# Ordering of PSUM bank reuse around the expert-pair loop (gate-row copies, state products, expert products) in a fused mLSTM/HGRN2/MoE step kernel

A Trainium2 kernel in raw Bass, reviewed for correctness before it was run.

## The reference

~~~python
import math
import jax, jax.numpy as jnp
from jax import lax
import numpy as np
D_MODEL = 1024
BATCH = 1
SEQ = 256
DEPTH = 1
DEC_BATCH = 8
DEC_SEQ = 4
PAST_LEN = 2048
PAGE_SIZE = 128
D_PLE = 256
MIX_A = D_MODEL // 2
MIX_B = D_MODEL - MIX_A
H_A = 4
DV_A = MIX_A // H_A
DK_A = DV_A // 2
H_B = 4
DV_B = MIX_B // H_B
DK_B = DV_B
N_EXPERTS = 32
TOP_K = 4
D_FF = D_MODEL
SWIGLU_LIMIT = 7.0
SWIGLU_ALPHA = 1.702
CHUNK = 64
EXPERT_BLOCK = 128
LN_EPS = 1e-5
NORM_EPS = 1e-6
LB_FLOOR = 1e-20
DEEPNORM_ALPHA = (2 * DEPTH) ** 0.25
DEEPNORM_BETA = (8 * DEPTH) ** -0.25
SPLIT_SIZES = (H_A * DK_A, H_A * DK_A, MIX_A, MIX_A, H_A, H_A, H_B * DK_B, H_B * DK_B, MIX_B, MIX_B)
N_IN = sum(SPLIT_SIZES)
SPLIT_POINTS = tuple(int(s) for s in np.cumsum(SPLIT_SIZES)[:-1])
kernel_name = 'mlstm_hgrn2_moe_deepnorm_step'
def _layernorm(x, g, b):
    xf = x.astype(jnp.float32)
    mu = jnp.mean(xf, axis=-1, keepdims=True)
    var = jnp.mean(jnp.square(xf - mu), axis=-1, keepdims=True)
    y = (xf - mu) * lax.rsqrt(var + LN_EPS) * g.astype(jnp.float32) + b.astype(jnp.float32)
    return y.astype(x.dtype)
def _head_rmsnorm(h, g):
    H, Dv = h.shape[-2:]
    h = h * lax.rsqrt(jnp.mean(jnp.square(h), axis=-1, keepdims=True) + NORM_EPS)
    return h * g.astype(jnp.float32).reshape(H, Dv)
def _chunk_len(T):
    return CHUNK if T % CHUNK == 0 else T
def _to_chunks(a, L):
    B, T = a.shape[:2]
    return jnp.swapaxes(a.reshape((B, T // L, L) + a.shape[2:]), 0, 1)
def _from_chunks(a):
    nc, B, L = a.shape[:3]
    return jnp.swapaxes(a, 0, 1).reshape((B, nc * L) + a.shape[3:])
def _masked_exp(log_v, mask):
    return jnp.where(mask, jnp.exp(jnp.where(mask, log_v, 0.0)), 0.0)
def _mlstm_scan(q, k, v, i_log, f_log, C0, n0, m0):
    T = q.shape[1]
    L = _chunk_len(T)
    causal = jnp.tril(jnp.ones((L, L), dtype=bool))[None, :, :, None]
    def step(carry, xs):
        C, n, m = carry
        qc, kc, vc, ic, fc = xs
        b = jnp.cumsum(fc, axis=1)
        m_t = jnp.maximum(b + m[:, None], b + lax.cummax(ic - b, axis=1))
        inter = jnp.exp(b + m[:, None] - m_t)
        log_d = b[:, :, None] - b[:, None, :] + ic[:, None, :] - m_t[:, :, None]
        d = _masked_exp(log_d, causal)
        s = jnp.einsum('bthd,bshd->btsh', qc, kc) * d
        num = jnp.einsum('btsh,bshv->bthv', s, vc) + inter[..., None] * jnp.einsum('bthd,bhdv->bthv', qc, C)
        den = jnp.sum(s, axis=2) + inter * jnp.einsum('bthd,bhd->bth', qc, n)
        h = num / jnp.maximum(jnp.abs(den), jnp.exp(-m_t))[..., None]
        m_new = m_t[:, -1]
        w = jnp.exp(b[:, -1:] - b + ic - m_new[:, None])
        decay = jnp.exp(b[:, -1] + m - m_new)
        C = decay[..., None, None] * C + jnp.einsum('bsh,bshd,bshv->bhdv', w, kc, vc)
        n = decay[..., None] * n + jnp.einsum('bsh,bshd->bhd', w, kc)
        return (C, n, m_new), h
    xs = tuple(_to_chunks(a, L) for a in (q, k, v, i_log, f_log))
    (C, n, m), h = lax.scan(step, (C0, n0, m0), xs)
    return _from_chunks(h), C, n, m
def _hgrn2_scan(q, k, v, f_log, S0):
    T = q.shape[1]
    L = _chunk_len(T)
    causal = jnp.tril(jnp.ones((L, L), dtype=bool))[None, :, :, None, None]
    def step(S, xs):
        qc, kc, vc, fc = xs
        g = jnp.cumsum(fc, axis=1)
        dec = _masked_exp(g[:, :, None] - g[:, None, :], causal)
        a = jnp.sum(qc[:, :, None] * kc[:, None] * dec, axis=-1)
        o = jnp.einsum('btsh,bshv->bthv', a, vc) + jnp.einsum('bthd,bhdv->bthv', qc * jnp.exp(g), S)
        g_last = g[:, -1]
        S = jnp.exp(g_last)[..., None] * S + jnp.einsum('bshd,bshv->bhdv', kc * jnp.exp(g_last[:, None] - g), vc)
        return S, o
    xs = tuple(_to_chunks(a, L) for a in (q, k, v, f_log))
    S, o = lax.scan(step, S0, xs)
    return _from_chunks(o), S
def _mixer(x, C0, n0, m0, S0, w_in_l, ig_bias_l, fg_bias_l, norm_a_l, lb_l, norm_b_l, w_out_l):
    B, T, _ = x.shape
    f32 = jnp.float32
    proj = jnp.einsum('btd,dn->btn', x, w_in_l).astype(f32)
    qa, ka, va, oa, ia, fa, qb, fb, ib, gb = jnp.split(proj, SPLIT_POINTS, axis=-1)
    qa = qa.reshape(B, T, H_A, DK_A)
    ka = ka.reshape(B, T, H_A, DK_A) * (DK_A ** -0.5)
    va = va.reshape(B, T, H_A, DV_A)
    i_log = ia + ig_bias_l.astype(f32)
    f_log = jax.nn.log_sigmoid(fa + fg_bias_l.astype(f32))
    h_a, C, n, m = _mlstm_scan(qa, ka, va, i_log, f_log, C0.astype(f32), n0.astype(f32), m0.astype(f32))
    h_a = jax.nn.sigmoid(oa) * _head_rmsnorm(h_a, norm_a_l).reshape(B, T, MIX_A)
    lb = lb_l.reshape(H_B, DK_B)
    zf = fb.reshape(B, T, H_B, DK_B)
    f_log_b = jnp.logaddexp(jnp.log(jnp.maximum(lb, LB_FLOOR)), jnp.log1p(-lb) + jax.nn.log_sigmoid(zf))
    k_b = (1.0 - lb) * jax.nn.sigmoid(-zf)
    q_b = jax.nn.silu(qb).reshape(B, T, H_B, DK_B)
    v_b = ib.reshape(B, T, H_B, DV_B)
    o_b, S = _hgrn2_scan(q_b, k_b, v_b, f_log_b, S0.astype(f32))
    h_b = jax.nn.silu(gb) * _head_rmsnorm(o_b, norm_b_l).reshape(B, T, MIX_B)
    h = jnp.concatenate([h_a, h_b], axis=-1).astype(x.dtype)
    return h @ w_out_l, C, n, m, S
def _moe(x, w_router_l, b_router_l, wg, bg, wu, bu, wd, bd):
    B, T, D = x.shape
    n_tok = B * T
    xt = x.reshape(n_tok, D)
    logits = (xt @ w_router_l + b_router_l).astype(jnp.float32)
    top_v, top_i = lax.top_k(logits, TOP_K)
    gates = jax.nn.softmax(top_v, axis=-1)
    n_assign = n_tok * TOP_K
    e_flat = top_i.reshape(-1)
    order = jnp.argsort(e_flat)
    e_sorted = e_flat[order]
    tok_sorted = (order // TOP_K).astype(jnp.int32)
    gate_sorted = gates.reshape(-1)[order]
    counts = jnp.bincount(e_flat, length=N_EXPERTS)
    padded = (counts + EXPERT_BLOCK - 1) // EXPERT_BLOCK * EXPERT_BLOCK
    start = jnp.cumsum(counts) - counts
    pend = jnp.cumsum(padded)
    pstart = pend - padded
    dest = pstart[e_sorted] + jnp.arange(n_assign) - start[e_sorted]
    n_rows = -(-n_assign // EXPERT_BLOCK) * EXPERT_BLOCK + N_EXPERTS * EXPERT_BLOCK
    n_blocks = n_rows // EXPERT_BLOCK
    row_tok = jnp.zeros((n_rows,), jnp.int32).at[dest].set(tok_sorted)
    row_gate = jnp.zeros((n_rows,), jnp.float32).at[dest].set(gate_sorted)
    block_e = jnp.clip(jnp.searchsorted(pend, jnp.arange(n_blocks) * EXPERT_BLOCK, side='right'), 0, N_EXPERTS - 1)
    xin = xt[row_tok].reshape(n_blocks, EXPERT_BLOCK, D)
    def expert_block(args):
        xb, e = args
        gate = xb @ wg[e] + bg[e]
        up = xb @ wu[e] + bu[e]
        gate = jnp.minimum(gate, SWIGLU_LIMIT)
        up = jnp.clip(up, -SWIGLU_LIMIT, SWIGLU_LIMIT)
        glu = gate * jax.nn.sigmoid(gate * SWIGLU_ALPHA)
        return ((up + 1.0) * glu) @ wd[e] + bd[e]
    y_rows = lax.map(expert_block, (xin, block_e)).reshape(n_rows, D)
    y = jax.ops.segment_sum(y_rows.astype(jnp.float32) * row_gate[:, None], row_tok, num_segments=n_tok)
    return y.reshape(B, T, D).astype(x.dtype)
def setup_inputs(seed: int = 0) -> dict:
    key = jax.random.key(seed)
    ks = jax.random.split(key, 32)
    f32 = jnp.float32
    def nrm(k, shape, scale=1.0):
        return scale * jax.random.normal(k, shape, f32)
    return {
        'x_prompt': nrm(ks[0], (BATCH, SEQ, D_MODEL)),
        'x_sample': nrm(ks[1], (DEC_BATCH, DEC_SEQ, D_MODEL)),
        'state_mlstm_C': nrm(ks[2], (DEPTH, DEC_BATCH, H_A, DK_A, DV_A), 0.5),
        'state_mlstm_n': nrm(ks[3], (DEPTH, DEC_BATCH, H_A, DK_A), 0.5),
        'state_mlstm_m': nrm(ks[4], (DEPTH, DEC_BATCH, H_A)),
        'state_hgrn_S': nrm(ks[5], (DEPTH, DEC_BATCH, H_B, DK_B, DV_B), 0.5),
        'p_prompt': nrm(ks[6], (DEPTH, BATCH, SEQ, D_PLE)),
        'p_sample': nrm(ks[7], (DEPTH, DEC_BATCH, DEC_SEQ, D_PLE)),
        'ln_in_g': 1.0 + nrm(ks[8], (D_MODEL,), 0.02),
        'ln_in_b': nrm(ks[9], (D_MODEL,), 0.02),
        'w_in': nrm(ks[10], (DEPTH, D_MODEL, N_IN), D_MODEL ** -0.5),
        'mlstm_ig_bias': nrm(ks[11], (DEPTH, H_A), 0.1),
        'mlstm_fg_bias': jnp.linspace(3.0, 6.0, H_A, dtype=f32)[None, :] + nrm(ks[12], (DEPTH, H_A), 0.1),
        'mlstm_norm_g': 1.0 + nrm(ks[13], (DEPTH, MIX_A), 0.02),
        'hgrn_lb_logits': nrm(ks[14], (DEPTH, H_B * DK_B), 0.1),
        'hgrn_norm_g': 1.0 + nrm(ks[15], (DEPTH, MIX_B), 0.02),
        'w_out': nrm(ks[16], (DEPTH, D_MODEL, D_MODEL), DEEPNORM_BETA * D_MODEL ** -0.5),
        'ln1_g': 1.0 + nrm(ks[17], (DEPTH, D_MODEL), 0.02),
        'ln1_b': nrm(ks[18], (DEPTH, D_MODEL), 0.02),
        'w_router': nrm(ks[19], (DEPTH, D_MODEL, N_EXPERTS), D_MODEL ** -0.5),
        'b_router': nrm(ks[20], (DEPTH, N_EXPERTS), 0.01),
        'w_gate': nrm(ks[21], (DEPTH, N_EXPERTS, D_MODEL, D_FF), D_MODEL ** -0.5),
        'b_gate': nrm(ks[22], (DEPTH, N_EXPERTS, D_FF), 0.01),
        'w_up': nrm(ks[23], (DEPTH, N_EXPERTS, D_MODEL, D_FF), D_MODEL ** -0.5),
        'b_up': nrm(ks[24], (DEPTH, N_EXPERTS, D_FF), 0.01),
        'w_down': nrm(ks[25], (DEPTH, N_EXPERTS, D_FF, D_MODEL), DEEPNORM_BETA * D_FF ** -0.5),
        'b_down': nrm(ks[26], (DEPTH, N_EXPERTS, D_MODEL), 0.01),
        'w_ple_gate': nrm(ks[27], (DEPTH, D_MODEL, D_MODEL), D_MODEL ** -0.5),
        'w_ple_proj': nrm(ks[28], (DEPTH, D_PLE, D_MODEL), D_PLE ** -0.5),
        'ln2_g': 1.0 + nrm(ks[29], (DEPTH, D_MODEL), 0.02),
        'ln2_b': nrm(ks[30], (DEPTH, D_MODEL), 0.02),
    }
def reference(x_prompt, x_sample, state_mlstm_C, state_mlstm_n, state_mlstm_m, state_hgrn_S,
              p_prompt, p_sample, ln_in_g, ln_in_b, w_in, mlstm_ig_bias, mlstm_fg_bias,
              mlstm_norm_g, hgrn_lb_logits, hgrn_norm_g, w_out, ln1_g, ln1_b,
              w_router, b_router, w_gate, b_gate, w_up, b_up, w_down, b_down,
              w_ple_gate, w_ple_proj, ln2_g, ln2_b):
    f32 = jnp.float32
    lb_soft = jax.nn.softmax(hgrn_lb_logits.astype(f32), axis=0)
    lower_bounds = jnp.cumsum(lb_soft, axis=0) - lb_soft[0]
    def trunk(x, p, C_in, n_in, m_in, S_in):
        x = _layernorm(x, ln_in_g, ln_in_b)
        Cs, ns, ms, Ss = [], [], [], []
        for l in range(DEPTH):
            mix, C, n, m, S = _mixer(x, C_in[l], n_in[l], m_in[l], S_in[l], w_in[l], mlstm_ig_bias[l],
                                     mlstm_fg_bias[l], mlstm_norm_g[l], lower_bounds[l],
                                     hgrn_norm_g[l], w_out[l])
            x = _layernorm(DEEPNORM_ALPHA * x + mix, ln1_g[l], ln1_b[l])
            ple = jax.nn.sigmoid(x @ w_ple_gate[l]) * (p[l] @ w_ple_proj[l])
            ffn = _moe(x, w_router[l], b_router[l], w_gate[l], b_gate[l], w_up[l], b_up[l],
                       w_down[l], b_down[l])
            x = _layernorm(DEEPNORM_ALPHA * x + ffn + ple, ln2_g[l], ln2_b[l])
            Cs.append(C)
            ns.append(n)
            ms.append(m)
            Ss.append(S)
        return x, jnp.stack(Cs), jnp.stack(ns), jnp.stack(ms), jnp.stack(Ss)
    bp = x_prompt.shape[0]
    C_zero = jnp.zeros((DEPTH, bp, H_A, DK_A, DV_A), f32)
    n_zero = jnp.zeros((DEPTH, bp, H_A, DK_A), f32)
    m_zero = jnp.zeros((DEPTH, bp, H_A), f32)
    S_zero = jnp.zeros((DEPTH, bp, H_B, DK_B, DV_B), f32)
    y_prompt, C_p, n_p, m_p, S_p = trunk(x_prompt, p_prompt, C_zero, n_zero, m_zero, S_zero)
    y_sample, C_s, n_s, m_s, S_s = trunk(x_sample, p_sample, state_mlstm_C, state_mlstm_n,
                                         state_mlstm_m, state_hgrn_S)
    return (y_prompt, y_sample, C_p, n_p, m_p, S_p, C_s, n_s, m_s, S_s)
_drawn_inputs = setup_inputs
def setup_inputs(seed=0):
    import zlib
    import numpy as np
    out = dict(_drawn_inputs(seed))
    spreads = {}
    factors = {'mlstm_norm_g': 22.323,
     'hgrn_norm_g': 6.559,
     'b_router': 3.272,
     'b_gate': 24.919,
     'b_up': 36.112,
     'b_down': 8.0,
     'ln2_g': 8.433,
     'ln2_b': 8.03}
    for name, (base, spread) in spreads.items():
        noise = np.random.default_rng([zlib.crc32(name.encode()), seed]).standard_normal(out[name].shape)
        drawn = base * np.exp(spread * noise) if base else spread * noise
        out[name] = __import__('jax').numpy.asarray(drawn.astype(out[name].dtype))
    for name, factor in factors.items():
        out[name] = (out[name] * factor).astype(out[name].dtype)
    return out
~~~

## The kernel before

This version failed with a data race:

~~~text
PsumBankConflict: PSUM bank conflict (core 0): PE WRITE(ps) and the earlier Activation READ(ps) both use PSUM bank 7, partitions 0-31, and nothing orders them: the earlier instruction is Activation instruction #123 and engine PE is only synchronized with Activation instructions through #122. Two engines may not access one 2048-byte PSUM bank within the same 32-partition quadrant at the same time, reads included and whether or not their bytes overlap (here partitions 0-127 on Activation and 0-127 on PE): the bank is one single-ported RAM per partition and the hardware does not arbitrate. On trn2 the NEFF runs to completion and NRT reports TRAINIUM_NC_ERROR_TYPE_PSUM_COLLISION (NRT_EXEC_COMPLETED_WITH_ERR, code 1004), a colliding read can return corrupted data and a colliding Activation or DVE write is mostly dropped; measured for every pairing of a PE write, an Activation read or write and a DVE read or write in one block, clean across quadrants and across banks. Order the two with a semaphore wait, or put them on different banks. (neuron-cc's scheduler fences such pairs, in a pass concourse does not run; Tile serializes the accesses to each PSUM bank.)
Prior Instruction I-6867 : ACT Activation wait:S[gt_mm]>=1 out=[dt.float32@GT0_123_set:[[288, 128], [1, 288]]] in=[dt.float32@ps_set+3584:[[4096, 128], [1, 288]], 0, 1, 0] func=ActivationFunctionType.Copy  update:S[GT_ok]++1
[cut]
~~~

Parts that the change does not touch are left out, as marked.

~~~python
from contextlib import ExitStack
import numpy as np
import concourse.bass as bass
from concourse import mybir
F32 = mybir.dt.float32
BF16 = mybir.dt.bfloat16
I32 = mybir.dt.int32
U32 = mybir.dt.uint32
U8 = mybir.dt.uint8
ALU = mybir.AluOpType
ACT = mybir.ActivationFunctionType
AX_X = mybir.AxisListType.X
P = 128
D = 1024
KT = D // P
NP, NSEQ, TS = 256, 8, 4
NS = NSEQ * TS
NT = NP + NS
TILES = [(0, P), (P, P), (NP, NS)]
H = 4
DKA, DV = 64, 128
NE, TOPK = 32, 4
DPLE = 256
BLK = 64
NPAIR = NE // 2
NXP = (NT * TOPK - 1) // BLK // 2 + 1
NEXTRA = 2 * NXP
NBLK = NE + NEXTRA
CHUNKS = [BLK * c for c in range(1, -(-NT // BLK))]
ALPHA = 2.0 ** 0.25
LN_EPS, NORM_EPS, LB_FLOOR = 1e-5, 1e-6, 1e-20
STATE_PAIRS = 4
PLE_PAIR0 = 4
CB_BANKS = (0, 1, 6, 7, 4)
GATHERS = NPAIR - 2
LIMIT, SWIGLU_ALPHA = 7.0, 1.702
LEVELS = [1, 2, 4, 8, 16, 32, 64]
RING = 12
W_GROUPS = [2056, 1544, 2568, 0, 512, 3080, 1024]
IF_COL = 1536
IN_SLOTS = 4 * len(W_GROUPS)
OUT_SLOT0 = IN_SLOTS
PRE = OUT_SLOT0 + KT
PER = 6 * KT
CF_IDENT, CF_ONES, CF_TRI, CF_HEAD, CF_PMOD, CF_IOTA, CF_SEQ = 0, 128, 256, 384, 896, 1024, 1088
CF_W = 1096
# ... lines 47 to 71 left out
def trunk_step(nc, a, o):
# ... lines 73 to 81 left out
    with ExitStack() as ctx:
# ... lines 83 to 97 left out
        class Semaphores(dict):
            def __missing__(self, name):
                self[name] = ctx.enter_context(nc.semaphore(name))
                return self[name]
        S = Semaphores()
# ... lines 103 to 107 left out
        HT = xT
# ... lines 109 to 116 left out
        G = sb("G", [P, H, NT])
        KB, QB = sb("KB", [P, H, NT]), sb("QB", [P, H, NT])
        GB, OA = sb("GB", [P, H, NT]), sb("OA", [P, H, NT])
        QK = sb("QK", [P, 4, NT])
        T = [sb("T0", [P, H, NT])]
        EM = sb("EM", [P, H, NT])
        T += [sb(f"T{n}", [P, H, NT]) for n in (1, 2, 3)]
        V = sb("V", [P, 3, D])
# ... lines 125 to 168 left out
        VB = [view(b, 0, NSEQ * DV) for b in (T[1], T[2])]
# ... lines 170 to 180 left out
        GT = [over(f"GT{n}", [P, NT], "AB", 1152 * n, "AB") for n in range(3)]
        OH = over("OH", [P, 3, 4 * BLK], "AA", 3072, "AA")
        GW = over("GW", [P, 3, 2 * BLK], "AA", 0, "AA")
        ple_w = over("ple_w", [P, 10, P], "ln_g", 0, "ln_b")
        ple = over("ple", [P, NT], "ln_g", 5120, "ln_b")
        ps = ctx.enter_context(nc.psum_tensor("ps", [P, 8, 512], F32))
# ... lines 187 to 206 left out
        NLV = 2 + len(LEVELS)
        LVL_TILE = {12 + 2 * n: n for n in range(NLV)}
        NPROJ = 29
        rows_iota = cf[:, CF_IOTA:CF_IOTA + BLK]
        N_VB = 2 * H
        block = ctx.enter_context(nc.Block())
        @block.sync
        def _(sp):
# ... lines 215 to 233 left out
            def ple_load(c):
# ... lines 235 to 238 left out
                sp.dma_start(ple_w[:, KT:KT + 2, :], w_pp[:, :, c * P:(c + 1) * P]).then_inc(S["ple_w_in"], 16)
            for p in range(NPAIR):
                for w in range(3):
                    for k in range(KT):
# ... lines 243 to 246 left out
            def extra_weights(j, e):
                for n, (w, k, q) in enumerate((w, k, q) for w in range(3) for k in range(KT) for q in range(2)):
                    s = (PRE + n) % RING
                    sp.wait_ge(S["slots_used"], j * PER + (PRE + NPAIR * PER + n - RING + 1))
                    sp.dma_start(ring[:, s, :],
                                 w_ex[w][bass.ds(e[q], 1), k, :, :].rearrange("e p n -> p (e n)")
# ... lines 253 to 341 left out
        def _(pe):
# ... lines 343 to 495 left out
            def square_sums(sq, bank0, done):
                for n in range(3):
                    w = min(512, H * NT - n * 512)
                    last = mm(ps[:, bank0 + n, 0:w], ones, flat(sq)[:, n * 512:n * 512 + w], start=True, stop=True)
                last.then_inc(done, 1)
# ... lines 501 to 505 left out
                pe.wait_ge(S["rB_ok"], 1)
                for i, (t0, r) in enumerate(TILES):
                    for g in range(2):
                        last = nc.tensor.transpose(ps[0:r, 5 + i // 2, (2 * (i % 2) + g) * P:(2 * (i % 2) + g + 1) * P],
                                                   QK[:, 2 + g, t0:t0 + r], ident)
                last.then_inc(S["kat_mm"], 1)
            def transpose_keys_b():
                pe.wait_ge(S["kd_ok"], 1)
                pe.wait_ge(S["kat_ok"], 3)
                for i, (t0, r) in enumerate(TILES):
                    for h in range(H):
                        last = nc.tensor.transpose(ps[0:r, 5 + i, h * P:(h + 1) * P], T[0][:, h, t0:t0 + r], ident)
                last.then_inc(S["kbt_mm"], 1)
            for k in range(KT):
                if k == 0:
                    pe.wait_ge(S["mixed"], 1)
                if k == KT // 2:
                    transpose_keys_a()
                    pe.wait_ge(S["mixed"], 2)
                if k == KT - 2:
                    transpose_keys_b()
                slot_ready(OUT_SLOT0 + k)
                w = ring[:, (OUT_SLOT0 + k) % RING, :]
                for i, (t0, r) in enumerate(TILES):
                    for half in range(2):
                        last = mm(out_banks(i, half), HT[:, k, t0:t0 + r], w[:, half * 512:(half + 1) * 512],
                                  start=k == 0, stop=k == KT - 1)
                last.then_inc(S["slots_used"], 1)
            pe.wait_ge(S["kbt_ok"], 3)
            pe.wait_ge(S["old_ok"], 3)
            def state_done(last):
                last.then_inc(S["st_mm"], 1)
            def prompt_states():
                for h in range(H):
                    for i in range(2):
                        last = mm(ps[:, 5, h * DV:(h + 1) * DV], KBt[:, i, h * P:(h + 1) * P],
                                  V[:, i, 512 + h * DV:512 + (h + 1) * DV], start=i == 0, stop=i == 1)
                state_done(last)
                for h in range(H):
                    g, lo = h // 2, 64 * (h % 2)
                    for i in range(2):
                        mm(ps[lo:lo + 64, 6, g * DV:(g + 1) * DV], KAt[:, i, h * DKA:(h + 1) * DKA],
                           V[:, i, h * DV:(h + 1) * DV], start=i == 0, stop=i == 1)
                    for i in range(2):
                        mm(ps[lo:lo + 64, 6, 256 + g:257 + g], KAt[:, i, h * DKA:(h + 1) * DKA],
                           ones[:, 0:1], start=i == 0, stop=i == 1)
                mm(ps[:, 6, 320:320 + 2 * NSEQ], ident, n0[:, :, :].rearrange("p g b -> p (g b)"),
                   start=True, stop=False)
                for h in range(H):
                    g, lo = h // 2, 64 * (h % 2)
                    last = mm(ps[lo:lo + 64, 6, 320 + g * NSEQ:320 + (g + 1) * NSEQ],
                              KAt[0:NS, 2, h * DKA:(h + 1) * DKA], seq_of, start=False, stop=h >= 2)
                state_done(last)
            def sample_state(n):
                b0 = (5, 0, 6, 6, 6, 6)[n]
                b1 = b0 + 1
                if n >= 2:
                    pe.wait_ge(S["st_ok"], 2 + n - 1)
                heads = [n] if n < H else [2 * (n - H), 2 * (n - H) + 1]
                for q, bank in enumerate((b0, b1)):
                    old = S0[:, 4 * q:4 * q + 4, n, :] if n < H else C0[:, 4 * q:4 * q + 4, n - H, :]
                    last = mm(ps[:, bank, :], ident, old, start=True, stop=False)
                    for h in heads:
                        vb = h if n < H else H + h
                        pe.wait_ge(S["vb_ok"], vb + 1)
                        if n < H:
                            last = mm(ps[:, bank, :], KBt[0:NS, 2, h * P:(h + 1) * P],
                                      VB[vb % len(VB)][0:NS, q * 512:(q + 1) * 512], start=False, stop=True)
                        else:
                            lo = 64 * (h % 2)
                            last = mm(ps[lo:lo + 64, bank, :], KAt[0:NS, 2, h * DKA:(h + 1) * DKA],
                                      VB[vb % len(VB)][0:NS, q * 512:(q + 1) * 512], start=False, stop=True)
                last.then_inc(S["vb_used"], len(heads))
                pe.wait_ge(S["vb_used"], (heads[-1] if n < H else H + heads[-1]) + 1)
                pe.sem_inc(S["st_mm"], 1)
            def route(i):
                t0, r = TILES[i]
                pe.wait_ge(S["xT_ok"], 8 + 2 * i)
                if i == 0:
                    pe.wait_ge(S["router_in"], 32)
                if i == 2:
                    pe.wait_ge(S["logits_ok"], 1)
                for k in range(KT):
                    last = mm(ps[0:r, (4, 7, 4)[i], 0:NE], xT[:, k, t0:t0 + r], w_r[:, k, :],
                              start=k == 0, stop=k == KT - 1)
                last.then_inc(S["router_mm"], 1)
            def transpose_normed(i):
                pe.wait_ge(S["x_norm"], 4 + i)
                pe.wait_ge(S["r1_ok"], 6)
                transpose_x(i, 6, 2, x1)
            prompt_states()
            pe.wait_ge(S["st_ok"], 2)
            sample_state(0)
            transpose_normed(0)
            route(0)
            sample_state(1)
            transpose_normed(1)
            transpose_normed(2)
            route(1)
            route(2)
            pe.wait_ge(S["pick_ok"], 3)
            for i, (_, r) in enumerate(TILES):
                for j in range(i + 1):
                    rj = TILES[j][1]
                    mm(ps[:, 4, P + i * NE:P + (i + 1) * NE], (tri if j == i else ones)[0:rj, :], pick[0:rj, j, :],
                       start=j == 0, stop=j == i)
            for j, (_, r) in enumerate(TILES):
                last = mm(ps[:, 4, P + 3 * NE:P + 4 * NE], ones[0:r, :], pick[0:r, j, :], start=j == 0, stop=j == 2)
            last.then_inc(S["rank_mm"], 1)
            def gather(buf, k0, nk, bank, c0, w):
                for k in range(k0, k0 + nk):
                    for i, (_, r) in enumerate(TILES):
                        last = mm(ps[:, bank, (k - k0) * w:(k - k0 + 1) * w], x1[0:r, i, k * P:(k + 1) * P],
                                  OH[0:r, i, c0:c0 + w], start=i == 0, stop=i == 2)
                last.then_inc(S["rows_mm"], 1)
            def gates_to_rows(bank):
                for i, (t0, r) in enumerate(TILES):
                    last = nc.tensor.transpose(ps[:, bank, t0:t0 + r], GW[0:r, i, :], ident[0:r, 0:r])
                last.then_inc(S["gt_mm"], 1)
            def combine_unit(n, gt):
                i, halves = (n // 2, (n % 2,)) if n < 4 else (2, (0, 1))
                t0, r = TILES[i]
                for half in halves:
                    lo = 64 * half if n == 4 else 0
                    last = mm(ps[lo:lo + r, CB_BANKS[n], :], gt[:, t0:t0 + r], y_s[:, half * 512:(half + 1) * 512],
                              start=True, stop=True)
                last.then_inc(S["cb_mm"], 1)
            def ple_products(c):
                pe.wait_ge(S["ple_w_in"], 32 * (c + 1))
                for k in range(KT):
                    mm(ps[:, 6, 0:NT], ple_w[:, k, :], xT[:, k, :], start=k == 0, stop=k == KT - 1)
                for k in range(2):
                    last = mm(ps[:, 7, 0:NT], ple_w[:, KT + k, :], pT[:, k, :], start=k == 0, stop=k == 1)
                last.then_inc(S["ple_used"], 1)
            def ple_transposes(c):
                pe.wait_ge(S["ple_prod"], c + 1)
                for i, (t0, r) in enumerate(TILES):
                    last = nc.tensor.transpose(ps[0:r, 6, i * P:(i + 1) * P], ple[:, t0:t0 + r], ident)
                last.then_inc(S["ple_t"], 1)
            def products(p, first, bank0, lhs, w, sel_p, at_k, done):
                for half in range(2):
                    mm(ps[:, bank0 + half, :], sel_p[:, :, :].rearrange("p q s -> p (q s)"),
                       bias3[:, w, half * 512:(half + 1) * 512], start=True, stop=False)
                for k in range(KT):
                    slots = [(PRE + first + 2 * k + q) % RING for q in range(2)]
                    for q, s in enumerate(slots):
                        pe.wait_ge(slot_full[s], p * (16 * PER // RING) + 16 * ((PRE + first + 2 * k + q) // RING + 1))
                    for half in range(2):
                        for q, s in enumerate(slots):
                            last = mm(ps[64 * q:64 * q + 64, bank0 + half, :], lhs(k, q),
                                      ring[:, s, half * 512:(half + 1) * 512], start=False, stop=k == KT - 1)
                            if half == 1:
                                last.then_inc(S["slots_used"], 1)
                    if k in at_k:
                        at_k[k]()
                pe.wait_ge(S["slots_used"], p * PER + (PRE + first + 2 * KT))
                pe.sem_inc(done, 1)
            def x_cols(buf, c0):
                return lambda k, q: buf[:, k, c0 + 64 * q:c0 + 64 * q + 64]
            def h_transposes(p, half, bank):
                pe.wait_ge(S["h_ok"], p * 2 + (half + 1))
                for j in range(4):
                    c = (4 * half + j) * P
                    last = nc.tensor.transpose(ps[:, bank, j * P:(j + 1) * P], h_s[:, c:c + P], ident)
                last.then_inc(S["ht_mm"], 1)
            def transpose_p():
                pe.wait_ge(S["st_ok"], 8)
                pe.wait_ge(S["p_in"], 48)
                for i, (t0, r) in enumerate(TILES):
                    for g in range(2):
                        last = nc.tensor.transpose(ps[:, 6 + g, t0:t0 + r], p_in[0:r, i, g * P:(g + 1) * P], ident[0:r, 0:r])
                last.then_inc(S["pt_mm"], 1)
            pe.wait_ge(S["OH_ok"], 1)
            pe.wait_ge(S["st_ok"], 3)
            for n in range(2):
                gather(xTe[0], 4 * n, 4, 5 + n, 0, 128)
            pe.wait_ge(S["GW_ok"], 1)
            gates_to_rows(7)
            for p in range(NPAIR):
                tile = p - PLE_PAIR0 if 0 <= p - PLE_PAIR0 < KT else None
                at_g, at_u = {}, {}
                if p < STATE_PAIRS:
                    at_g[3] = lambda: sample_state(2 + p)
                if p == STATE_PAIRS - 1:
                    at_u[3] = transpose_p
                if tile is not None:
                    if tile == 0:
                        at_g[1] = lambda: pe.wait_ge(S["pT_ok"], 1)
                    at_g[3] = lambda: ple_products(tile)
                    at_u[3] = lambda: ple_transposes(tile)
                pe.wait_ge(S["xTe_ok"], (2, 4)[p] if p < 2 else 4 + 4 * (p // 2))
                pe.wait_ge(S["sel_ok"], p + 1)
                if p == 0:
                    pe.wait_ge(S["st_ok"], 4)
                lhs = x_cols(xTe[p // 2 % 2], 128 * (p % 2))
                products(p, 0, 0, lhs, 0, sel[p % 2], at_g, S["gate_mm"])
                if p >= 1:
                    pe.wait_ge(S["GT_ok"], min(p + 2, NPAIR))
                products(p, 2 * KT, 2, lhs, 1, sel[p % 2], at_u, S["up_mm"])
                if p >= 1:
                    pe.wait_ge(S["y_ok"], p)
                    pe.wait_ge(S["g_ok"], p + 1)
                    if p < STATE_PAIRS:
                        pe.wait_ge(S["st_ok"], 5 + p)
                    if p == STATE_PAIRS - 1:
                        pe.wait_ge(S["pT_ok"], 1)
                    if tile is not None:
                        pe.wait_ge(S["ple_added"], tile + 1)
                    for n in range(5):
                        combine_unit(n, GT[(p - 1) % 3])
                if p == 0:
                    pe.wait_ge(S["st_ok"], 5)
                    pe.wait_ge(S["GW_ok"], 2)
                    gates_to_rows(7)
                    gather(xTe[0], 0, 4, 4, 128, 128)
                    gather(xTe[0], 4, 4, 6, 128, 128)
                if p < GATHERS:
                    g, k0 = p // 2 + 1, 4 * (p % 2)
                    pe.wait_ge(S["OH_ok"], g + 1)
                    gather(xTe[g % 2], k0, 2, 5, 0, 256)
                    pe.wait_ge(S["u_ok"], 2 * p + 2)
                    gather(xTe[g % 2], k0 + 2, 2, 2, 0, 256)
                    pe.wait_ge(S["GW_ok"], p + 3)
                    gates_to_rows(3)
                if p >= 1:
                    pe.wait_ge(S["cb_added"], 5 * p)
                for half in range(2):
                    h_transposes(p, half, half)
                if p < GATHERS:
                    pe.wait_ge(S["xTe_ok"], 6 + 2 * p)
                pe.wait_ge(S["hTe_ok"], 2 * p + 2)
                products(p, 4 * KT, 4, lambda k, q: hTe[:, k, 64 * q:64 * q + 64], 2, sel[p % 2], {}, S["y_mm"])
            pe.wait_ge(S["y_ok"], NPAIR)
            for n in range(5):
                combine_unit(n, GT[(NPAIR - 1) % 3])
            extra = pe.value_load(n_exti[0:1, 0:1], min_val=0, max_val=NXP)
            with pe.If(extra > 0):
                with pe.Fori(0, NXP) as j:
                    with pe.If(extra > j):
                        p = j + NPAIR
                        pe.wait_ge(S["cb_added"], j * 5 + 5 * NPAIR)
                        pe.wait_ge(S["OH_ok"], j + (NPAIR // 2 + 1))
                        for n in range(2):
                            gather(xTe[0], 4 * n, 4, 5 + n, 0, 128)
                        pe.wait_ge(S["GW_ok"], j + (NPAIR + 1))
                        gates_to_rows(7)
                        pe.wait_ge(S["xTe_ok"], j * 2 + (2 * GATHERS + 6))
                        pe.wait_ge(S["sel_ok"], j + (NPAIR + 1))
                        products(p, 0, 0, x_cols(xTe[0], 0), 0, sel[0], {}, S["gate_mm"])
                        products(p, 2 * KT, 2, x_cols(xTe[0], 0), 1, sel[0], {}, S["up_mm"])
                        pe.wait_ge(S["g_ok"], j + (NPAIR + 1))
                        for half in range(2):
                            h_transposes(p, half, half)
                        pe.wait_ge(S["hTe_ok"], j * 2 + (2 * NPAIR + 2))
                        products(p, 4 * KT, 4, lambda k, q: hTe[:, k, 64 * q:64 * q + 64], 2, sel[0], {}, S["y_mm"])
                        pe.wait_ge(S["GT_ok"], j + (NPAIR + 1))
                        pe.wait_ge(S["y_ok"], j + (NPAIR + 1))
                        for n in range(5):
                            combine_unit(n, GT[0])
        @block.scalar
        def _(act):
            step = Steps(act, S["act_steps"])
            def f(out, in_, func, **kw):
                return nc.scalar.activation(out, in_, func, **kw)
            def norm_scale(i, n):
                act.wait_ge(S["ln_var"], n)
                r = TILES[i][1]
                step(f(mv[0:r, i, 2:3], mv[0:r, i, 1:2], ACT.Ln, bias=eps[0:r, 0:1]))
                f(mv[0:r, i, 3:4], mv[0:r, i, 2:3], ACT.Exp, scale=-0.5).then_inc(S["ln_rstd"], 1)
            def copy_xT(i, first, bank0):
                t0, r = TILES[i]
                for q in range(2):
                    act.wait_ge(S["xt_mm"], first + 2 * i + q + 1)
                    f(xT[:, 4 * q:4 * q + 4, t0:t0 + r], ps[:, bank0 + q, 0:4 * r].rearrange("p (k t) -> p k t", k=4),
                      ACT.Copy).then_inc(S["xT_ok"], 1)
            act.wait_ge(S["setup"], 1)
            for i in range(3):
                norm_scale(i, i + 1)
                if i:
                    copy_xT(i - 1, 0, 6)
            copy_xT(2, 0, 6)
            def copy_values(base, off):
                for i, (_, r) in enumerate(TILES):
                    act.wait_ge(S["vt_mm"], base + i + 1)
                    f(V[0:r, i, off:off + 512], ps[0:r, 6 + (base + i) % 2, :], ACT.Copy).then_inc(S["v_ok"], 1)
            dest = [(G, j) for j in range(4)] + [(QB, j) for j in range(4)] + [(T[3], j) for j in range(4)] + \
                   [(None, 0)] + [(QK, j) for j in range(4)] + [(va_T, j) for j in range(4)] + \
                   [(GB, j) for j in range(4)] + [(OA, j) for j in range(4)]
            def decays(n):
                w = T[n % 2][:, :, :] if n < NLV - 1 else T[n % 2][:, :, 0:NP]
                act.wait_ge(S["sub_ok"], n)
                step(f(w, w, ACT.Abs))
                f(w, w, ACT.Exp, scale=-1.0).then_inc(S["w_ok"], 1)
            for c, (buf, j) in enumerate(dest):
                act.wait_ge(S["proj_mm"], c + 1)
                if c == 8:
                    act.wait_ge(S["bias_ok"], 1)
                if c == 25:
                    act.wait_ge(S["g_ok"], 1)
                    act.wait_ge(S["rows_ok"], 1)
                if buf is None:
                    step(f(rows[:, 0, :], ps[0:H, c % 3, 0:NT], ACT.Copy))
                    f(rows[:, 1, :], ps[32:32 + H, c % 3, 0:NT], ACT.Copy).then_inc(S["proj_ok"], 1)
                else:
                    f(buf[:, j, :], ps[:, c % 3, 0:NT], ACT.Copy,
                      scale=DKA ** -0.5 if buf is QK and j >= 2 else 1.0).then_inc(S["proj_ok"], 1)
                if c == 4:
                    act.wait_ge(S["z_ok"], 1)
                    f(T[0][:, :, :], G[:, :, :], ACT.Exp, scale=-1.0).then_inc(S["e_ok"], 1)
                    act.wait_ge(S["lb_max"], 1)
                    f(lb[:, 1, :], lb[:, 1, :], ACT.Exp).then_inc(S["lb_exp"], 1)
                if c == 7:
                    act.wait_ge(S["proj_ok"], 8)
                    f(T[2][:, :, :], QB[:, :, :], ACT.Exp, scale=-1.0).then_inc(S["eq_ok"], 1)
                if c == 8:
                    act.wait_ge(S["f_ok"], 1)
                    f(G[:, :, :], G[:, :, :], ACT.Ln).then_inc(S["lnf_ok"], 1)
                if c == 12:
                    decays(1)
                if c == 13:
                    copy_values(0, 512)
                    act.wait_ge(S["f_rows"], 1)
                    step(f(rows[:, 2, :], rows[:, 1, :], ACT.Abs))
                    step(f(rows[:, 2, :], rows[:, 2, :], ACT.Exp, scale=-1.0))
                    f(rows[:, 2, :], rows[:, 2, :], ACT.Ln, bias=eps[0:H, 2:3]).then_inc(S["sp_rows"], 1)
                if c == 14:
                    decays(2)
                if c == 16:
                    decays(3)
                    act.wait_ge(S["m_rows"], 1)
                    step(f(rows[:, 2, :], rows[:, 2, :], ACT.Exp))
                    step(f(r_int[:, :], r_int[:, :], ACT.Exp))
                    f(rows[:, 1, :], rows[:, 3, :], ACT.Exp, scale=-1.0).then_inc(S["rows_ok"], 1)
                if c == 18:
                    decays(4)
                if c == 20:
                    decays(5)
                if c == 21:
                    copy_values(3, 0)
                if 22 <= c < 26:
                    act.wait_ge(S["rbc_mm"], c - 21)
                    f(EM[:, c - 22, :], ps[:, 7, 0:NT], ACT.Copy).then_inc(S["em_ok"], 1)
                if c == 22:
                    decays(6)
                if c == 24:
                    decays(7)
                if c == 26:
                    decays(8)
                    act.wait_ge(S["d_ok"], H)
                    step(f(AA[:, :, :, :], AA[:, :, :, :], ACT.Exp))
                    f(AAs[:, :, :], AAs[:, :, :], ACT.Exp).then_inc(S["d_exp"], 1)
                    step(f(qg[:, :, :], G[:, :, NP:NT], ACT.Exp))
                    f(decB[:, :, :], G[:, :, NP + TS - 1:NT:TS], ACT.Exp).then_inc(S["gexp"], 1)
            act.wait_ge(S["proj_ok"], NPROJ)
            act.wait_ge(S["lvl_ok"], NLV)
            f(T[2][:, :, :], GB[:, :, :], ACT.Sigmoid).then_inc(S["gates_sig"], 1)
            f(T[3][:, :, :], OA[:, :, :], ACT.Sigmoid).then_inc(S["gates_sig"], 1)
            act.wait_ge(S["hA_ok"], 1)
            f(T[2][:, :, :], EM[:, :, :], ACT.Square).then_inc(S["hA_sq"], 1)
            act.wait_ge(S["oB_mm"], 1)
            step(f(T[0][:, :, :], ps[:, 4:8, 0:NT], ACT.Copy))
            f(T[1][:, :, :], T[0][:, :, :], ACT.Square).then_inc(S["oB_sq"], 1)
            def inverse_rms(dst, bank0, done):
                sums = ps[:, bank0:bank0 + 3, :].rearrange("p b n -> p (b n)")[:, 0:H * NT]
                step(f(flat(dst), sums, ACT.Ln, scale=1.0 / DV, bias=eps[:, 1:2]))
                f(flat(dst), flat(dst), ACT.Exp, scale=-0.5).then_inc(done, 1)
            act.wait_ge(S["ssA_mm"], 1)
            inverse_rms(QB, 0, S["rA_ok"])
            act.wait_ge(S["ssB_mm"], 1)
            inverse_rms(T[1], 5, S["rB_ok"])
            act.wait_ge(S["mixed"], 2)
            for h in range(H):
                f(T[0][:, h, 0:NP], G[:, h, 0:NP], ACT.Exp, scale=-1.0, bias=G[:, h, NP - 1:NP]).then_inc(S["kd_exp"], 1)
            act.wait_ge(S["kd_sub"], 1)
            f(T[0][:, :, NP:NT], T[0][:, :, NP:NT], ACT.Exp).then_inc(S["kd_exp"], 1)
            act.wait_ge(S["kbt_mm"], 1)
            for i, (_, r) in enumerate(TILES):
                f(KBt[0:r, i, :], ps[0:r, 5 + i, :], ACT.Copy).then_inc(S["kbt_ok"], 1)
            def state_out(n):
                act.wait_ge(S["st_mm"], n + 1)
                if n == 0:
                    f(sp_s, ps[:, 5, :], ACT.Copy).then_inc(S["st_ok"], 1)
                elif n == 1:
                    step(f(cp_s, ps[:, 6, 0:256], ACT.Copy))
                    step(f(np_s[:, 0:2], ps[:, 6, 256:258], ACT.Copy))
                    f(np_s[:, 2:2 + 2 * NSEQ], ps[:, 6, 320:320 + 2 * NSEQ], ACT.Copy).then_inc(S["st_ok"], 1)
                else:
                    m = n - 2
# ... lines 894 to 918 left out
            def copy_gates(n, bank):
                act.wait_ge(S["gt_mm"], n + 1)
                f(GT[n % 3][:, :], ps[:, bank, 0:NT], ACT.Copy).then_inc(S["GT_ok"], 1)
            def swish(p):
                act.wait_ge(S["g_ok"], p + 1)
# ... lines 924 to 934 left out
            copy_gates(0, 7)
            for p in range(NPAIR):
                tile = p - PLE_PAIR0 if 0 <= p - PLE_PAIR0 < KT else None
                if p >= 1:
# ... lines 939 to 957 left out
                copy_h(p)
            copy_y(NPAIR - 1)
            extra = act.value_load(n_exti[0:1, 0:1], min_val=0, max_val=NXP)
            with act.If(extra > 0):
                with act.Fori(0, NXP) as j:
                    with act.If(extra > j):
                        p = j + NPAIR
                        for n in range(2):
                            act.wait_ge(S["rows_mm"], j * 2 + (2 * GATHERS + 5 + n))
                            f(xTe[0][:, 4 * n:4 * n + 4, 0:128], ps[:, 5 + n, :].rearrange("p (k s) -> p k s", k=4),
                              ACT.Copy).then_inc(S["xTe_ok"], 1)
                        act.wait_ge(S["gt_mm"], j + (NPAIR + 1))
                        f(GT[0][:, :], ps[:, 7, 0:NT], ACT.Copy).then_inc(S["GT_ok"], 1)
                        swish(p)
                        copy_h(p)
# ... lines 973 to 976 left out
        def _(dve):
# ... lines 978 to 1121 left out
            def gate_rows2():
                fl, ir, w, m, b, bm = (rows[:, q, :] for q in (1, 0, 2, 3, 4, 5))
                dve.wait_ge(S["sp_rows"], 1)
                step(stt(fl, fl, 0.0, w, ALU.min, ALU.subtract))
                step(nc.vector.tensor_tensor_scan(b, reset[0:H, 0, :], fl, 0.0, ALU.mult, ALU.add))
                step(nc.vector.tensor_copy(w, ir))
# ... lines 1128 to 1158 left out
            def score_decay(h):
                dve.wait_ge(S["rbc_mm"], h + 1)
                step(ts(AA[:, h, 0:2, :].rearrange("p i t -> p (i t)"), ps[:, 6, 0:NP], cols[:, 0, 0, h:h + 1], 0.0, ALU.add, ALU.min))
                step(ts(AA[:, h, 2, :], ps[:, 6, P:NP], cols[:, 1, 0, h:h + 1], 0.0, ALU.add, ALU.min))
                ts(AAs[:, h, :], ps[0:NS, 6, NP:NT], cols[0:NS, 2, 0, h:h + 1], 0.0, ALU.add, ALU.min).then_inc(S["d_ok"], 1)
                dve.wait_ge(S["d_ok"], h + 1)
            sub(1)
# ... lines 1166 to 1290 left out
            def gate_half(p):
                dve.wait_ge(S["gate_mm"], p + 1)
                ts(g_s[:, :], ps[:, 0:2, :].rearrange("p b n -> p (b n)"), LIMIT, None, ALU.min).then_inc(S["g_ok"], 1)
                dve.wait_ge(S["sg_ok"], p + 1)
                tt(g_s[:, :], g_s[:, :], h_s[:, :], ALU.mult).then_inc(S["gs_ok"], 1)
            def up_half(p):
                dve.wait_ge(S["up_mm"], p + 1)
                dve.wait_ge(S["gs_ok"], p + 1)
                for half in range(2):
                    c = slice(half * 512, (half + 1) * 512)
                    ts(h_s[:, c], ps[:, 2 + half, :], LIMIT, -LIMIT, ALU.min, ALU.max).then_inc(S["u_ok"], 1)
                    dve.wait_ge(S["u_ok"], p * 2 + (half + 1))
                    stt(h_s[:, c], h_s[:, c], 1.0, g_s[:, c], ALU.add, ALU.mult).then_inc(S["h_ok"], 1)
# ... lines 1304 to 1330 left out
            step(nc.vector.tensor_copy(blk_ci[:, :], blk_e[:, :]))
            step(ts(ext[:, 0, 0:NEXTRA], blk_e[:, NE:NBLK], float(NE - 1), None, ALU.min))
            step(nc.vector.tensor_copy(blk_ei[:, NE:NBLK], ext[:, 0, 0:NEXTRA]))
            step(ts(ext[:, 0, 0:NXP], iota[:, 0:NXP], 2.0, None, ALU.mult))
# ... lines 1335 to 1337 left out
            for i, (_, r) in enumerate(TILES):
                step(ts(xs[0:r, i, :], x1[0:r, i, :], ALPHA, None, ALU.mult))
            for p in range(NPAIR):
                tile = p - PLE_PAIR0 if 0 <= p - PLE_PAIR0 < KT else None
                if p == 0:
                    dve.wait_ge(S["gt_mm"], 1)
                    gate_matrix(1)
                if p >= 1:
                    dve.wait_ge(S["y_mm"], p)
                if p + 1 < NPAIR:
                    selector(p + 1, sel[(p + 1) % 2])
                if 1 <= p < GATHERS:
# ... lines 1350 to 1366 left out
                else:
                    add_shares(p - 1)
            add_shares(NPAIR - 1)
            extra = dve.value_load(n_exti[0:1, 0:1], min_val=0, max_val=NXP)
            with dve.If(extra > 0):
                with dve.Fori(0, NXP) as j:
                    with dve.If(extra > j):
                        dve.wait_ge(S["cb_added"], j * 5 + 5 * NPAIR)
                        for q in range(2):
                            e = dve.value_load(blk_ci[0:1, bass.ds(j * 2 + (NE + q), 1)], min_val=0, max_val=NE)
# ... lines 1377 to 1386 left out
                            if q == 1:
                                last.then_inc(S["GW_ok"], 1)
                        dve.wait_ge(S["GW_ok"], j + (NPAIR + 1))
                        dve.sem_inc(S["OH_ok"], 1)
                        tt(sel[0][:, :, :], cf[0:3 * NE, CF_PMOD:CF_PMOD + BLK].unsqueeze(1).to_broadcast([3 * NE, 2, BLK]),
                           blk_e[0:3 * NE, bass.ds(j * 2 + NE, 2)].unsqueeze(2).to_broadcast([3 * NE, 2, BLK]),
                           ALU.is_equal).then_inc(S["sel_ok"], 1)
                        gate_half(j + NPAIR)
                        up_half(j + NPAIR)
                        add_shares(j + NPAIR)
            dve.wait_ge(S["ln3_in"], 32)
            dve.wait_ge(S["cb_added"], extra * 5 + 5 * NPAIR)
            for i in range(3):
                norm_stats(i, 7 + i)
            for i in range(3):
                norm_apply(i, 7 + i)
_INS = ["x_prompt", "x_sample", "state_mlstm_C", "state_mlstm_n", "state_mlstm_m", "state_hgrn_S", "p_prompt",
# ... lines 1404 to 1406 left out
_OUTS = [(1, 256, 1024), (8, 4, 1024), (1, 1, 4, 64, 128), (1, 1, 4, 64), (1, 1, 4), (1, 1, 4, 128, 128),
         (1, 8, 4, 64, 128), (1, 8, 4, 64), (1, 8, 4), (1, 8, 4, 128, 128)]
def kernel(**inputs):
# ... lines 1410 to 1416 left out
    for name, value in given:
        v = _np.ascontiguousarray(value)
        arrays[f"in_{name}"] = v
        aps[name] = nc.dram_tensor(f"in_{name}", v.shape, _mybir.dt.from_np(v.dtype), kind="ExternalInput").ap()
    outs = [nc.dram_tensor(f"out_{n}", shape, _mybir.dt.float32, kind="ExternalOutput").ap()
# ... lines 1422 to 1426 left out
~~~

## The change

The change orders the tensor engine's expert-pair loop behind the scalar engine's evacuation of the first transposed gate matrix. On the first trip PE waits for `GT_ok` to reach 1 before starting the gate products. The wait before the up products becomes unconditional, with the value 1 on trip 0 and `min(p + 2, NPAIR)` on later trips. PSUM bank 7 can then pass from the gate transposes to the deferred state product without overlap.

~~~diff
--- before.py
+++ after.py
@@ -692,16 +692,17 @@
                     if tile == 0:
                         at_g[1] = lambda: pe.wait_ge(S["pT_ok"], 1)
                     at_g[3] = lambda: ple_products(tile)
                     at_u[3] = lambda: ple_transposes(tile)
+                if p == 0:
+                    pe.wait_ge(S["GT_ok"], 1)
                 pe.wait_ge(S["xTe_ok"], (2, 4)[p] if p < 2 else 4 + 4 * (p // 2))
                 pe.wait_ge(S["sel_ok"], p + 1)
                 if p == 0:
                     pe.wait_ge(S["st_ok"], 4)
                 lhs = x_cols(xTe[p // 2 % 2], 128 * (p % 2))
                 products(p, 0, 0, lhs, 0, sel[p % 2], at_g, S["gate_mm"])
-                if p >= 1:
-                    pe.wait_ge(S["GT_ok"], min(p + 2, NPAIR))
+                pe.wait_ge(S["GT_ok"], min(p + 2, NPAIR) if p >= 1 else 1)
                 products(p, 2 * KT, 2, lhs, 1, sel[p % 2], at_u, S["up_mm"])
                 if p >= 1:
                     pe.wait_ge(S["y_ok"], p)
                     pe.wait_ge(S["g_ok"], p + 1)
~~~

## The check

The check is the build for the chip, then a run in the instruction-level simulator with its race detector on. The run must end, and the outputs must be finite and agree with the reference within bounds. The ways it can end:

A. it passes
B. a data race: two accesses to the same memory (SBUF, PSUM or DRAM) that nothing orders, a PSUM bank conflict among them
C. a semaphore race: a wait that different increments can meet, or an increment or clear that is not ordered with a wait and can change what the wait sees
D. deadlock or hang: instructions wait on each other for ever, whether the build finds the cycle, the simulator stops, or the run times out
E. NaN or inf turns up in an output or on the way
F. wrong values: finite, but they differ from the reference by more than the check allows
G. a read of memory that was never written or still holds another tile's data, or an access out of bounds
H. the build refuses the kernel: no space, an operand or instruction that the hardware rules do not allow, or a check of the builder such as low-precision accumulation
I. the chip stops the program with an error

## The review, before the run

**The reported conflict.** `gates_to_rows(7)` runs before the loop and raises `gt_mm` to 1. ACT reads bank 7 in `copy_gates(0, 7)` and raises `GT_ok`. The next PE write to bank 7 is `sample_state(2)`, hung on `at_g[3]` at p = 0, whose banks are 6 and 7. The old waits reached ACT only through `xTe_ok >= 2`, which fits "through #122" with the copy as #123. The new `pe.wait_ge(S["GT_ok"], 1)` precedes `products(p, 0, 0, ...)`, so it covers #123. The second edit repeats the value 1 at p = 0 and leaves p >= 1 unchanged.

**Deadlock from the new wait.** `copy_gates(0, 7)` stands before ACT's pair loop and needs `gt_mm >= 1`, which PE raises before its own loop. No cycle is added.

**Bank 7 and bank 6 afterwards.**
- At p = 0, `gates_to_rows(7)` and the gather into bank 6 wait `st_ok >= 5`, so `sample_state(2)` has been evacuated.
- At p = 1, `sample_state(3)` writes bank 7 before the `GT_ok >= 3` wait. Its own wait is only `st_ok >= 4`. Safety rests on `xTe_ok >= 6` and `hTe_ok >= 2` at the end of trip 0. `copy_h(p)` closes ACT's trip, so `copy_gates(1, 7)` is covered if it lies in ACT's trip 0. That call is in the part left out. **This place deserves the least trust.**
- At p = 2 and 3, `cb_added >= 5*(p-1)` from the trip before frees banks 6 and 7. The combine itself waits `st_ok >= 5 + p`, and `pT_ok` at p = 3.
- For p = 4 to 11, the PLE products follow the same `cb_added` wait. `ple_prod` guards the transposes and `ple_added` guards the combine.

**Banks 0 and 1.** At p = 0, `st_ok >= 4` frees them from `sample_state(1)`. Afterwards `hTe_ok`, `g_ok >= p+1` and `cb_added >= 5*p` separate gate products, combine and h transposes.

**Banks 2 and 3.** The gather and `gates_to_rows(3)` follow `u_ok >= 2p+2`. The next up products follow `xTe_ok >= 6+2p` and `GT_ok >= p+2` in the new trip's numbering. At p = 14 and 15 the bound is 16, and copies n = 0..15 supply exactly 16.

**Banks 4 and 5.** Combine unit 4 and the gather wait `y_ok >= p`. The y products wait `cb_added >= 5p` and, while gathers run, `xTe_ok`. At p = 0, bank 4 held the ranks; `GW_ok >= 2` comes from DVE's pair loop, after any earlier DVE read of them.

**Counts.** `xTe_ok` is 2 before the loop, gains 2 extra at p = 0 and 2 per gather trip. That gives 6+2p and ends at 32, matching `4 + 4 * (p // 2)` at p = 14 and 15. `rows_mm` ends at 32 and the extra block waits for 33 and 34. `GW_ok` and `gt_mm` end at 16 and the extra block asks for 17. `cb_added` ends at 80.

**SBUF reuse.**
- `GT[(p+2)%3]` is the buffer the combine read in the same trip. `copy_gates(p+2)` waits for a `gt_mm` that PE raises after that combine.
- `sel` is rewritten only after `y_mm >= p`.
- `xTe` halves are refilled after their last reader in PE order.
- DVE's first rewrite of `GW` waits `gt_mm >= 1`. The later `GW` and `OH` rewrites are hidden.

**Accumulation.** Each product opens with a full-bank `start=True` bias matmul and adds into partition halves afterwards. By the Trainium skill's PSUM page, the clear covers the bank over the written quadrants, so no open group is erased. Unit 4 of the combine writes partitions 0–31 and 64–95, which are separate quadrants.

**Closures.** The lambdas over `p` and `tile` are called in the same trip.

**Shapes and numerics.** The edit adds only waits, so shapes, dtypes and values are untouched. The pair loop beyond the conflict was not exercised by the failed run, so hidden ACT order, `GW`/`OH` guards and aliased buffers remain the residual risk.

Chances: A 0.62, B 0.24, C 0.01, D 0.03, E 0.01, F 0.05, G 0.02, H 0.01, I 0.01.

Forecast: A

## The result

The version read memory that it had not written, or went out of bounds.

~~~text
RuntimeError: Attempt to read data for sbuf tensor g_s_119 (id: 76) accessed memory that's potentially conflicting with
  - OA_66 (line 91, 
~~~

## The repair

A later version passed the same check. Against the failing version:

~~~diff
--- before.py
+++ after.py
@@ -699,19 +699,19 @@
                 pe.wait_ge(S["sel_ok"], p + 1)
                 if p == 0:
                     pe.wait_ge(S["st_ok"], 4)
                 lhs = x_cols(xTe[p // 2 % 2], 128 * (p % 2))
                 products(p, 0, 0, lhs, 0, sel[p % 2], at_g, S["gate_mm"])
                 pe.wait_ge(S["GT_ok"], min(p + 2, NPAIR) if p >= 1 else 1)
                 products(p, 2 * KT, 2, lhs, 1, sel[p % 2], at_u, S["up_mm"])
                 if p >= 1:
                     pe.wait_ge(S["y_ok"], p)
-                    pe.wait_ge(S["g_ok"], p + 1)
+                    pe.wait_ge(S["gl_ok"], p + 1)
                     if p < STATE_PAIRS:
                         pe.wait_ge(S["st_ok"], 5 + p)
                     if p == STATE_PAIRS - 1:
                         pe.wait_ge(S["pT_ok"], 1)
                     if tile is not None:
                         pe.wait_ge(S["ple_added"], tile + 1)
                     for n in range(5):
                         combine_unit(n, GT[(p - 1) % 3])
                 if p == 0:
@@ -748,19 +748,19 @@
                         pe.wait_ge(S["OH_ok"], j + (NPAIR // 2 + 1))
                         for n in range(2):
                             gather(xTe[0], 4 * n, 4, 5 + n, 0, 128)
                         pe.wait_ge(S["GW_ok"], j + (NPAIR + 1))
                         gates_to_rows(7)
                         pe.wait_ge(S["xTe_ok"], j * 2 + (2 * GATHERS + 6))
                         pe.wait_ge(S["sel_ok"], j + (NPAIR + 1))
                         products(p, 0, 0, x_cols(xTe[0], 0), 0, sel[0], {}, S["gate_mm"])
                         products(p, 2 * KT, 2, x_cols(xTe[0], 0), 1, sel[0], {}, S["up_mm"])
-                        pe.wait_ge(S["g_ok"], j + (NPAIR + 1))
+                        pe.wait_ge(S["gl_ok"], j + (NPAIR + 1))
                         for half in range(2):
                             h_transposes(p, half, half)
                         pe.wait_ge(S["hTe_ok"], j * 2 + (2 * NPAIR + 2))
                         products(p, 4 * KT, 4, lambda k, q: hTe[:, k, 64 * q:64 * q + 64], 2, sel[0], {}, S["y_mm"])
                         pe.wait_ge(S["GT_ok"], j + (NPAIR + 1))
                         pe.wait_ge(S["y_ok"], j + (NPAIR + 1))
                         for n in range(5):
                             combine_unit(n, GT[0])
         @block.scalar
@@ -915,19 +915,19 @@
             def copy_rows(n, dst):
                 act.wait_ge(S["rows_mm"], n + 1)
                 f(dst, ps[:, copy_bank(n), :].rearrange("p (k s) -> p k s", k=dst.shape[1]), ACT.Copy).then_inc(S["xTe_ok"], 1)
             def copy_bank(n):
                 return (5, 6, 4, 6)[n] if n < 4 else (5, 2)[n % 2]
             def copy_gates(n, bank):
                 act.wait_ge(S["gt_mm"], n + 1)
                 f(GT[n % 3][:, :], ps[:, bank, 0:NT], ACT.Copy).then_inc(S["GT_ok"], 1)
             def swish(p):
-                act.wait_ge(S["g_ok"], p + 1)
+                act.wait_ge(S["gl_ok"], p + 1)
                 f(h_s[:, :], g_s[:, :], ACT.Sigmoid, scale=SWIGLU_ALPHA).then_inc(S["sg_ok"], 1)
             def copy_h(p):
                 for half in range(2):
                     act.wait_ge(S["ht_mm"], p * 2 + (half + 1))
                     f(hTe[:, 4 * half:4 * half + 4, :], ps[:, half, :].rearrange("p (j s) -> p j s", j=4),
                       ACT.Copy).then_inc(S["hTe_ok"], 1)
             def copy_y(p):
                 act.wait_ge(S["y_mm"], p + 1)
                 f(y_s[:, :], ps[:, 4:6, :].rearrange("p b n -> p (b n)"), ACT.Copy).then_inc(S["y_ok"], 1)
@@ -1285,19 +1285,19 @@
                     i, halves = (n // 2, (n % 2,)) if n < 4 else (2, (0, 1))
                     r = TILES[i][1]
                     for half in halves:
                         lo = 64 * half if n == 4 else 0
                         x = xs[0:r, i, half * 512:(half + 1) * 512]
                         last = tt(x, x, ps[lo:lo + r, CB_BANKS[n], :], ALU.add)
                     last.then_inc(S["cb_added"], 1)
             def gate_half(p):
                 dve.wait_ge(S["gate_mm"], p + 1)
-                ts(g_s[:, :], ps[:, 0:2, :].rearrange("p b n -> p (b n)"), LIMIT, None, ALU.min).then_inc(S["g_ok"], 1)
+                ts(g_s[:, :], ps[:, 0:2, :].rearrange("p b n -> p (b n)"), LIMIT, None, ALU.min).then_inc(S["gl_ok"], 1)
                 dve.wait_ge(S["sg_ok"], p + 1)
                 tt(g_s[:, :], g_s[:, :], h_s[:, :], ALU.mult).then_inc(S["gs_ok"], 1)
             def up_half(p):
                 dve.wait_ge(S["up_mm"], p + 1)
                 dve.wait_ge(S["gs_ok"], p + 1)
                 for half in range(2):
                     c = slice(half * 512, (half + 1) * 512)
                     ts(h_s[:, c], ps[:, 2 + half, :], LIMIT, -LIMIT, ALU.min, ALU.max).then_inc(S["u_ok"], 1)
                     dve.wait_ge(S["u_ok"], p * 2 + (half + 1))
~~~

## Which parts matter

Each of these was run through the same check:

- the repair without its part at lines 757 to 757 (from `pe.wait_ge(S["g_ok"], j + (NPAIR + 1))`) of the failing version: passed the check
- only the part of the repair at lines 924 to 924 (from `act.wait_ge(S["g_ok"], p + 1)`) of the failing version: deadlocked ("DeadlockException: Deadlock detected! / simulate(): machine quiescent with 56 timeline(s) still parked — deadlock: /   core 0 I-2140: parked on SemWait { wait: SyncWait { sync_type: semaphore, id: 139, ant_name: Some("vb_used"), wait_mode: sem_ge_imm, wait_value: Some(4), wait_reg: None }, receive_overhead_ns: 35 }")
- the repair without its part at lines 708 to 708 (from `pe.wait_ge(S["g_ok"], p + 1)`) of the failing version: deadlocked ("DeadlockException: Deadlock detected! / simulate(): machine quiescent with 26 timeline(s) still parked — deadlock: /   core 0 I-2142: parked on SemWait { wait: SyncWait { sync_type: semaphore, id: 139, ant_name: Some("vb_used"), wait_mode: sem_ge_imm, wait_value: Some(5), wait_reg: None }, receive_overhead_ns: 35 }")
- the repair without its part at lines 1294 to 1294 (from `ts(g_s[:, :], ps[:, 0:2, :].rearrange("p b n -> p (b n)"), LIMIT, None`) of the failing version: deadlocked ("DeadlockException: Deadlock detected! / simulate(): machine quiescent with 56 timeline(s) still parked — deadlock: /   core 0 I-2140: parked on SemWait { wait: SyncWait { sync_type: semaphore, id: 139, ant_name: Some("vb_used"), wait_mode: sem_ge_imm, wait_value: Some(4), wait_reg: None }, receive_overhead_ns: 35 }")
- only the part of the repair at lines 708 to 708 (from `pe.wait_ge(S["g_ok"], p + 1)`) of the failing version: read memory that it had not written, or went out of bounds, as before
- only the part of the repair at lines 757 to 757 (from `pe.wait_ge(S["g_ok"], j + (NPAIR + 1))`) of the failing version: read memory that it had not written, or went out of bounds, as before

## Why

**The fault.** One semaphore, `g_ok`, serves two unrelated phases. `Semaphores.__missing__` keys by name, so every `S["g_ok"]` is the same counter.

In the projection phase ACT executes `act.wait_ge(S["g_ok"], 1)` at `c == 25`. Counting `dest` (4+4+4+1+4+4+4), that is the first column of `OA`. ACT got past this wait, so some line left out above had raised `g_ok` to at least 1 before the expert loop.

In the expert loop `gate_half(p)` raises the same counter after writing `g_s`. `swish(p)` waits `act.wait_ge(S["g_ok"], p + 1)` and then reads `g_s`. At p = 0 it asks for 1, which the old increment already supplies.

ACT therefore does not wait for DVE. DVE's write of `g_s` must wait for `gate_mm >= 1`, which PE raises only after all of `products(0, ...)` for the gate. ACT's Sigmoid reads `g_s` first. The message says those bytes conflict with `OA`, so `g_s` lies over `OA` and still held its data. The message does not name the reader. `swish(0)` is the first reader in the code, and DVE's own reads follow its own write of `g_s`.

With one stale increment, every later wait would also be one trip early. `swish(p)` would be met by the clamp of trip p-1. PE's `pe.wait_ge(S["g_ok"], p + 1)` before `combine_unit`, which writes banks 0 and 1, would not cover DVE's read of those banks in trip p. The run stopped before showing this.

**The repair.** It gives the expert phase its own counter, `gl_ok`. That counter starts at 0 and only `gate_half` raises it, so `gl_ok >= p + 1` means that trip p's clamp is done. This is a cure: the missing order now exists.

**The runs of parts.**
- The ACT line (924) and the DVE line (1294) belong together. With only 924, or without 1294, nothing raises `gl_ok`. The wait in `swish(0)` stands before its `sg_ok` increment. DVE's `gate_half(0)` waits for `sg_ok >= 1` before it raises `gs_ok`, and `up_half(0)` waits for `gs_ok >= 1` before it raises `u_ok`. PE's trip 0 waits for `u_ok >= 2` before trip 1. So PE does not reach `sample_state(3)`. `vb_used` has had three increments, which agrees with the parked wait for 4.
- Without 708, PE in trip 1 runs `sample_state(3)`, bringing `vb_used` to 4, and then asks for `g_ok >= 2`. No loop line raises `g_ok` any more. `sample_state(4)` stands in trip 2, behind that wait, which agrees with the parked wait for 5. It also indicates that the earlier phase leaves `g_ok` at exactly 1.
- Only 708, or only 757, leaves ACT's wait as it was, and the read fails as before.
- Without 757 the check passes, so that wait is not needed on this input. The likely reason is that `extra` is 0. If the extra body ran, it would ask for `g_ok >= 17` of a counter left at 1 and hang (not run).

**What has nothing to do with it.** The two `GT_ok` waits of the change are not the cause, and the passing version keeps them. The earlier version already had the shared name. It stopped at a PE write to bank 7 that nothing ordered after ACT's copy of the first gates. That copy stands before `swish(0)` in ACT's code, and the defect had not shown. Whether both `GT_ok` waits are needed was not run.

**Not settled.** The line that raises `g_ok` early, the line parked on `vb_used` (PE's own wait in `sample_state` follows its own increment), and ACT's exact order within trip 0 are left out above.

## On a chip

It would do harm: no line shown holds ACT back, so the Sigmoid would take leftover `OA` bytes as gate values, or could later take what the previous trip left in `g_s`, and the experts would give wrong numbers without an error. The early combine into banks 0 and 1 could also meet DVE's read of them, which the Trainium skill's PSUM page says raises a collision error and corrupts reads. The first rests on the code, the second on the code and that page; neither was run on a chip.

## The review in hindsight

The step that went wrong is "`hTe_ok`, `g_ok >= p+1` and `cb_added >= 5*p` separate gate products, combine and h transposes." It assumed that `g_ok` starts the loop at 0 and that only `gate_half` raises it. The "Counts" paragraph totals `xTe_ok`, `rows_mm`, `GW_ok`, `gt_mm` and `cb_added`, but never `g_ok`.

The visible code was enough to raise the doubt. `act.wait_ge(S["g_ok"], 1)` at `c == 25` is a second, earlier use of the name, and `__missing__` returns one semaphore per name. A wait for 1 that must pass in the projection phase means the counter is at least 1 before `swish(0)` asks for 1. The exact starting value, the line in which `swish` reads `g_s`, and the memory that `g_s` shares with `OA` stood in left-out lines.

The review also followed `g_s` nowhere. Its SBUF list covers `GT`, `sel`, `xTe`, `GW` and `OH`, and "aliased buffers" appears only as a residual risk. It was right that the new waits close the reported conflict and add no deadlock. It noted that the failed run had not exercised the pair loop beyond the conflict, yet it gave G 0.02 and C 0.01.

## What to carry to other kernels

When semaphores are made by name, search the whole kernel for every wait and increment of each name before trusting a count. A wait for 1 or more that passes in an earlier phase shows that the counter does not start a later loop at 0, unless something clears or lowers it in between. When a change clears the first error, follow the code past that point as if it were new, since the earlier run never tested it. When a semaphore is renamed, move its increment and all its waits together: the runs with only some of the executed ones moved failed the check, and a wait on a path the input may not enter can be missed without failing.
